# A change to a kernel

A Trainium2 kernel in raw Bass. Each change is traced through the code before it is run; then its result is given, and at the end why.

## The inputs

From the reference program:

~~~python
D_MODEL = 1024
BATCH = 1
SEQ = 256
DEPTH = 2
GRID_W = 64
CTX_LEN = 256
N_MIXERS = 3
CHUNK = 64
EPS = 1e-6
ALPHA = (2 * DEPTH) ** 0.25
BETA = (8 * DEPTH) ** -0.25
M_INNER = 2 * D_MODEL
M_HEADS = 4
M_DV = M_INNER // M_HEADS
M_DQK = M_DV // 2
M_CONV = 3
A_HEADS = 8
A_QLORA = 384
A_KVLORA = 256
A_DNOPE = 128
A_DROPE = 64
A_DV = 128
ROPE_BASE = 10000.0
Q_BLOCK = 128
G_HEADS = 4
G_DK = D_MODEL // (2 * G_HEADS)
G_DV = D_MODEL // G_HEADS
G_RANK = 16
G_TAU = 16.0
FFN_DIM = 2816
FFN_CONV = 3
D_MIX = D_MODEL
N_MIXERS_2 = 4
GROUP_W = D_MIX // N_MIXERS_2
N_PARTS = 10
D_IN = N_PARTS * GROUP_W
CONV_A_K = 31
DIFF_HEADS = 4
DIFF_DQK = GROUP_W // (2 * DIFF_HEADS)
DIFF_DV = 2 * DIFF_DQK
ROPE_HALF = DIFF_DQK // 2
CHUNK_2 = 128
SG_GROUPS = 4
SG_DIM = GROUP_W // SG_GROUPS
CONV_D_K = 3
D_FF = 4 * D_MODEL
_drawn_inputs = setup_inputs
def setup_inputs(seed=0):
    out = dict(first_inputs(seed))
    for name, value in second_inputs(seed + 1).items():
        if name != "x":
            out[name + "_2"] = value
    return out
def setup_inputs(seed=0):
    import zlib
    import numpy as np
    out = dict(_drawn_inputs(seed))
    spreads = {}
    factors = {'ada_b': 3.916,
     'ffn_conv_b': 8.0,
     'm_conv_b': 6.625,
     'm_norm_g': 8.0,
     'a_w_dq': 8.0,
     'a_q_norm': 8.0,
     'a_w_uq': 8.0,
     'a_w_dkv': 4.399,
     'a_kv_norm': 8.0,
     'a_w_ukv': 3.143,
     'a_w_out': 4.073,
     'conv_a_b_2': 8.0,
     'ln_a_g_2': 7.239,
     'ln_a_b_2': 64.0,
     'lam_q1_2': 3.938,
     'lam_k1_2': 5.672,
     'lam_q2_2': 8.0,
     'lam_k2_2': 8.0,
     'subln_g_2': 7.194,
     'sg_ln_g_2': 7.737,
     'sg_ln_b_2': 64.0,
     'sg_b_2': 7.562,
     'norm2_g_2': 3.477}
    for name, (base, spread) in spreads.items():
        noise = np.random.default_rng([zlib.crc32(name.encode()), seed]).standard_normal(out[name].shape)
        drawn = base * np.exp(spread * noise) if base else spread * noise
        out[name] = jnp.asarray(drawn.astype(out[name].dtype))
    for name, factor in factors.items():
        out[name] = (out[name] * factor).astype(out[name].dtype)
    return out
~~~

## The kernel

This version passes the check below. Parts that the changes do not touch are left out, as marked.

~~~python
import math
from contextlib import ExitStack
import numpy as np
import concourse.bass as bass
from concourse import mybir
F32 = mybir.dt.float32
F32R = mybir.dt.float32r
ALU = mybir.AluOpType
ACT = mybir.ActivationFunctionType
AX_X = mybir.AxisListType.X
P = 128
D = 1024
DT = D // P
CTX = 256
T = 512
LAT = slice(CTX, T)
EPS = 1e-6
# ... lines 18 to 31 left out
ADA_PACE = {"og": (1, 1), "up": (0, 1), "v": (1, 1), "qk": (1, 1), "mo": (1, 1), "f1": (0, 1), "z0": (0, 1), "z1": (0, 1),
# ... lines 33 to 35 left out
def rng(full):
    return slice(0, T) if full else LAT
# ... lines 38 to 40 left out
    def __init__(self, name, source, k_tiles, groups, full=True, token_major=False, freed_by="act", row0=0,
                 kc=None):
        self.name, self.source, self.k_tiles, self.groups = name, source, k_tiles, groups
        self.full, self.token_major, self.freed_by, self.row0 = full, token_major, freed_by, row0
        self.width = len(groups[0])
# ... lines 46 to 51 left out
def plan():
# ... lines 53 to 80 left out
        full = l == 0
# ... lines 82 to 106 left out
    for u, (ph, g, c, _, _) in enumerate(units):
        count, every = ADA_PACE.get(ph.name, ADA_PACE.get(ph.name[:2], (1, 2)))
# ... lines 109 to 126 left out
nsq_after = list(np.cumsum([8, 8, 2, 3, 8, 8] + [8, 2, 2, 1, 1, 8] * 2 + [8]).tolist())
# ... lines 128 to 147 left out
def two_stacks(nc, A):
    with ExitStack() as ctx:
# ... lines 150 to 152 left out
        def sem(name):
            if name not in sems:
                sems[name] = ctx.enter_context(nc.semaphore(name))
            return sems[name]
# ... lines 157 to 163 left out
        ones = sb("ones", [P, P])
        ident = sb("ident", [P, P])
# ... lines 166 to 168 left out
        small = sb("small", [P, 64])
# ... lines 170 to 174 left out
        TMP = xv[:, 8 * T:16 * T].rearrange("p (t n) -> p t n", n=T)
        V = xv[:, :].rearrange("p (s e) -> p s e", e=4 * T)
        MEAN, RSTD = TMP[:, 6], TMP[:, 7]
# ... lines 178 to 190 left out
        WD = wgt[:, 0:3072].rearrange("p (d n) -> p d n", d=2)
# ... lines 192 to 247 left out
        PS = ctx.enter_context(nc.psum_tensor("PS", [P, 8, T], F32))
# ... lines 249 to 251 left out
        def SQ(n):
            return TMP[:, 4 + n % 2]
# ... lines 254 to 256 left out
        def _(sp):
# ... lines 258 to 264 left out
            sp.dma_start(crow[:].rearrange("p v k -> p (v k)"), A["crow"][0:1, :].broadcast_to([P, 2 * D])).then_inc(sem("crow_in0"), 16)
# ... lines 266 to 279 left out
        def _(pool):
# ... lines 281 to 317 left out
            pool.dma_start(crow[:].rearrange("p v k -> p (v k)"), A["crow"][1:2, :].broadcast_to([P, 2 * D])).then_inc(sem("crow_in1"), 16)
# ... lines 319 to 327 left out
            for l in range(2):
# ... lines 329 to 331 left out
                for g in range(4):
                    pool.dma_start(sgb[64 * (g % 2):64 * (g % 2) + 64, g // 2, :],
                                   A["sgb"][l, g:g + 1, :].broadcast_to([64, P])).then_inc(sem("mix_in"), 16)
            pool.wait_ge(sem("final"), 8)
# ... lines 336 to 342 stand in the diff
                    for k in range(8):
                        at = m * UNIT + k * P
                        mm = pe.matmul(PS[:, 7, 2 * m:2 * m + 2], xv[:, at:at + P], cond[:, 0, k, :],
                                       start=(k == 0), stop=(k == 7))
                    if m % 2:
                        mm.then_inc(sem("ada_sum"), 1)
                pe.wait_ge(sem("first_scale"), 16)
                for m in range(8, 16):
                    for v in range(2):
                        at = v * UNIT + (m - 8) * P
                        mm = pe.matmul(PS[:, 7, 2 * m + v:2 * m + v + 1], first_acc[:, at:at + P], ones[:, 0:1],
                                       start=True, stop=True)
                    if m % 2:
                        mm.then_inc(sem("ada_sum"), 1)
            def linear(name, hi, lo, ready=(), each=None, behind=None, between=None):
                ph = LIN[name]
                for what, value in ready:
                    pe.wait_ge(sem(what), value)
                r = rng(ph.full)
                for g in range(len(ph.groups)):
                    for c, ks in enumerate(ph.chunks):
                        u = ph.u0 + g * ph.nch + c
                        s = w_slot(u)
                        pe.wait_ge(sem("w_split"), u + 1)
                        for m in range(ph.tpg):
                            t = ph.t0 + g * ph.tpg + m
                            if c == 0 and t >= BANKS:
                                freed, n = TILES[t - BANKS]
                                pe.wait_ge(sem(f"free_{freed}"), n)
                            for kk, k in enumerate(ks):
                                if each and g == 0 and m == 0:
                                    pe.wait_ge(sem(each[0]), each[1] + k + 1)
                                if ph.token_major:
                                    at = slice(kk * ph.width, (kk + 1) * ph.width)
                                    pairs = [(hi(k)[:, m * P:(m + 1) * P], w_hi[:, s, at]),
                                             (hi(k)[:, m * P:(m + 1) * P], w_lo[:, s, at]),
                                             (lo(k)[:, m * P:(m + 1) * P], w_hi[:, s, at])]
                                    out = PS[:, t % BANKS, 0:ph.width]
                                else:
                                    at = slice(kk * ph.width + m * P, kk * ph.width + (m + 1) * P)
                                    pairs = [(w_hi[:, s, at], hi(k)), (w_hi[:, s, at], lo(k)), (w_lo[:, s, at], hi(k))]
                                    out = PS[:, t % BANKS, r]
                                for i, (a, b) in enumerate(pairs):
                                    mm = pe.matmul(out, a, b, start=(k == 0 and i == 0),
                                                   stop=(k == ph.k_tiles - 1 and i == 2))
                            if c == ph.nch - 1:
                                mm.then_inc(sem("tile_done"), 1)
                            elif m == ph.tpg - 1:
                                mm.then_inc(sem("unit_used"), 1)
                        if between:
                            between(g, c)
                    if behind:
                        behind(g)
            def sum_squares(n, bank, cols, lhs, width):
                for i in range(n):
                    if i == 0:
                        if ncall[0] > 0:
                            pe.wait_ge(sem("var"), ncall[0])
                        ncall[0] += 1
                    nsq[0] += 1
# ... lines 403 to 422 stand in the diff
            mx = (lambda k: m_hi[:, k, :], lambda k: m_lo[:, k, :])
            heads = (hs_hi, lambda k: m_lo[:, k, :])
            hx = lambda full: (lambda k: h_hi[:, k, rng(full)], lambda k: h_lo[:, k, rng(full)])
            hid = lambda full: (lambda k: hid_hi[:, k, rng(full)], lambda k: hid_lo[:, k, rng(full)])
            linear("up", *h0, each=("h_lo", 0))
            linear("v", *mx, each=("up_lo", 0))
            def gate_products():
                pe.wait_ge(sem("gate_wlo"), 1)
                for k in range(16):
                    w = slice(k * 16, (k + 1) * 16)
                    for i, (a, b) in enumerate(((gate_hi, m_hi), (gate_hi, m_lo), (gate_lo, m_hi))):
                        mm = pe.matmul(PS[0:16, 4, :], a[:, w], b[:, k, :], start=(k == 0 and i == 0), stop=(k == 15 and i == 2))
                mm.then_inc(sem("gate_mm"), 1)
# ... lines 436 to 441 left out
            def gate_columns():
                pe.wait_ge(sem("gate_m"), 1)
                pe.wait_ge(sem("gate_pre"), 4)
                for i in range(4):
                    for b in range(4):
                        at = 16 * i + 4 * b
                        mm = pe.transpose(PS[:, 4, at:at + 4], gates[:, 2 + i, b * P:(b + 1) * P], ident[0:4, 0:4])
                mm.then_inc(sem("gcol_t"), 1)
# ... lines 450 to 457 left out
            def gate_tile(h, b):
                ph, n = LIN["og"], 4 * h + b
                for c in range(4):
# ... lines 461 to 467 left out
                    for kk in range(2):
                        k, at = 2 * c + kk, slice(kk * T, (kk + 1) * T)
                        tok = slice(b * P, (b + 1) * P)
                        for i, (x, w) in enumerate(((m_hi[:, k, tok], w_hi), (m_hi[:, k, tok], w_lo), (m_hi[:, 8 + k, tok], w_hi))):
                            mm = pe.matmul(PS[:, 6 + n % 2, :], x, w[:, w_slot(u), at],
                                           start=(k == 0 and i == 0), stop=(k == 7 and i == 2))
                    if c < 3 and b == 3:
                        mm.then_inc(sem("unit_used"), 1)
                mm.then_inc(sem("tile_done"), 1)
            def head_scores(h):
# ... lines 478 to 480 left out
                for b in range(4):
                    if h:
                        pe.wait_ge(sem("pv_used"), 4 * h - 4 + (1, 1, 2, 3)[b])
                    bank, cols = score_span(b)
                    for kk in range(2):
                        mm = pe.matmul(PS[:, bank, cols], qk[:, 2 * h + kk, b * P:(b + 1) * P],
                                       qk[:, 8 + 2 * h + kk, 0:CTX if b < 2 else T], start=(kk == 0), stop=(kk == 1))
                    mm.then_inc(sem("scores"), 1)
            def turn_weights(h):
                for b in range(4):
# ... lines 491 to 495 left out
                    for s in range(2 if b < 2 else 4):
                        bank, at = ((4, 5, 3, 3)[s], b * P if s < 2 else (s - 2) * CTX + (b - 2) * P)
                        mm = pe.transpose(PS[:, bank, at:at + P], WD[:, 0, lo + s * P:lo + (s + 1) * P], ident[:])
                mm.then_inc(sem("wt_t"), 1)
            def head_values(h):
                pe.wait_ge(sem("wt"), 3 * (h + 1))
                for b in range(4):
                    n = 2 if b < 2 else 4
                    for s in range(n):
                        at = s * T + b * P if s < 2 else 2 * T + (s - 2) * CTX + (b - 2) * P
                        mm = pe.matmul(PS[:, b, :], WD[:, 1, :][:, at:at + P], V[:, s, h * T:(h + 1) * T],
                                       start=(s == 0), stop=(s == n - 1))
                    mm.then_inc(sem("pv"), 1)
            def turn_heads(h, banks):
# ... lines 510 to 512 left out
                for e in range(4):
                    if e == 3 and h < NH - 1:
                        pe.wait_ge(sem("wraw"), 8 * (h + 2))
                    for b in range(4):
                        mm = pe.transpose(PS[:, banks[e], b * P:(b + 1) * P], gated(h, b)[:, e * P:(e + 1) * P], ident[:])
                    mm.then_inc(sem("hs_t"), 1)
# ... lines 519 to 534 left out
            residual_product("mout", *heads, True, True, ready=[("pv_used", 14)], each=("hs_lo", 0), between=behind_mout)
            def feed_forward(tag, full, n_h):
                mean, n = tag[0] == "f", 11 if tag[0] == "f" else 16
                linear(f"{tag}in0", *hx(full), each=("h_lo", 8 * n_h))
                linear(f"{tag}out0", *hid(full), each=("hid_lo", hid0[tag]))
                linear(f"{tag}in1", *hx(full))
                residual_product(f"{tag}out1", *hid(full), full, mean, each=("hid_lo", hid0[tag] + n))
            feed_forward("f0", True, 1)
# ... lines 543 to 553 stand in the diff
            pe.wait_ge(sem("free_act"), LIN["uqr"].free0 + LIN["uqr"].n_tiles)
            pe.wait_ge(sem("arope_in"), 32)
            for i in range(5):
                src = kr[:, LAT] if i == 4 else qr[:, i, :]
# ... lines 558 to 568 left out
            def mla_values(h):
# ... lines 570 to 572 left out
                for s in range(4):
                    mm = pe.matmul(PS[:, 2 + h % 2, 0:CTX], vm[:, s, h * P:(h + 1) * P],
                                   TMP[:, 2 + s // 2, (s % 2) * CTX:(s % 2 + 1) * CTX], start=(s == 0), stop=(s == 3))
                mm.then_inc(sem("att_o"), 1)
            mla_scores(0)
            for i in range(16):
# ... lines 579 to 583 left out
                for s in range(4):
                    mm = pe.matmul(PS[:, 4 + i % 2, s * P:(s + 1) * P], TMP[:, i % 2, s * P:(s + 1) * P], scale_of(i, 0),
                                   start=True, stop=True)
                mm.then_inc(sem("att_t"), 1)
# ... lines 588 to 590 left out
            residual_product("aout", *hl, False, True, ready=[("o_lo", 8)])
            feed_forward("f1", False, 3)
            item = [16]
# ... lines 594 to 600 stand in the diff
                toks = range(4) if full else range(2, 4)
                def sum_two(first, what):
                    for j in range(2):
                        pe.wait_ge(sem(what), 2 * l + j + 1)
                        mm = pe.matmul(PS[:, 4, r], ones[:], first(j), start=(j == 0), stop=(j == 1))
                    mm.then_inc(sem("xsum"), 1)
                def spatial_gate(g):
                    if g == 3:
                        sum_two(lambda j: z[:, 12 + j, r], "sv_in")
                        pe.wait_ge(sem("lam_prod"), l + 1)
                        pe.matmul(PS[:, 6, 0:2], ones[0:32, :], small[0:32, 48:50], start=True, stop=True)\
                            .then_inc(sem("lam_mm"), 1)
                    if g == 5:
                        sum_squares(2, 5, r, ones[:], n)
                    if g == 6:
                        pe.wait_ge(sem("sv_done"), 2 * (l + 1))
                        pe.wait_ge(sem("lam_exp"), l + 1)
                        for s in toks:
                            for j in range(2):
                                at = (s % 2) * CTX + j * P
                                mm = pe.transpose(PS[:, (6, 4)[s // 2], at:at + P], z[:, 12 + j, s * P:(s + 1) * P], ident[:])
                        mm.then_inc(sem("st_t"), 1)
                    if g == 7:
                        pe.wait_ge(sem("mix_in"), 112 * (l + 1))
                        pe.wait_ge(sem("stok"), l + 1)
                        for j in range(2):
                            for s in toks:
                                for gi in range(2):
                                    c = 2 * j + gi
                                    mm = pe.matmul(PS[64 * gi:64 * gi + 64, 5 + j, s * P:(s + 1) * P],
                                                   stok[:, s, c * 64:(c + 1) * 64], sgw[:, c, :], start=True, stop=True)
                            mm.then_inc(sem("sg_mm"), 1)
# ... lines 633 to 637 left out
                for s in range(4):
                    for j in range(2):
                        mm = pe.transpose(PS[:, 2 + s // 2, (s % 2) * CTX + j * P:(s % 2) * CTX + (j + 1) * P],
                                          z[:, 8 + j, s * P:(s + 1) * P], ident[:])
                    if s % 2:
                        mm.then_inc(sem("vt"), 1)
# ... lines 644 to 648 left out
                pe.wait_ge(sem("var"), ncall[0])
                items = [(h, s) for h in range(4) for s in toks]
                base = item[0]
                def scores(i):
# ... lines 653 to 655 left out
                    for j in range(2):
                        b = 64 * (h % 2) + 32 * j
                        mm = pe.matmul(PS[:, 2 * (i % 2) + j, 0:nk], z[b:b + 32, 4 + h // 2, s * P:(s + 1) * P],
                                       z[b:b + 32, 6 + h // 2, 0:nk], start=True, stop=True)
                    mm.then_inc(sem("att_s"), 1)
                def values(h):
# ... lines 662 to 664 left out
                    for c, nks in ([(slice(0, CTX), 2)] if full else []) + [(LAT, 4)]:
                        for ks in range(nks):
                            mm = pe.matmul(PS[64 * (h % 2):64 * (h % 2) + 64, 6, c], vtok[:, ks, h * 64:(h + 1) * 64],
                                           probs_t[:, ks, c], start=(ks == 0), stop=(ks == nks - 1))
                    mm.then_inc(sem("att_o"), 1)
                scores(0)
                for i, (h, s) in enumerate(items):
# ... lines 672 to 675 left out
                    for ks in range(2 if s < 2 else 4):
                        for j in range(2):
                            mm = pe.matmul(PS[:, 4 + i % 2, ks * P:(ks + 1) * P], probs[:, i % 2, j, ks * P:(ks + 1) * P],
                                           scale_of(i, j), start=(j == 0), stop=(j == 1))
                    mm.then_inc(sem("att_t"), 1)
# ... lines 681 to 684 left out
                for j in range(2):
                    sum_squares(1, 5, r, drot[:, 1, :], n)
                residual_product(f"wo{l}", *hx(full), full, False, ready=[("y_lo", 8 * (l + 1))])
# ... lines 688 to 694 stand in the diff
                    s, w = w_slot(u), A["units_width"][u]
                    act.wait_ge(sem(f"raw_in{s}"), 16 * (u // RING + 1))
                    if u >= RING:
                        act.wait_ge(sem(UNITS[u - RING][3]), UNITS[u - RING][4])
                    act.activation(w_hi[:, s, 0:w], raw[:, s, 0:w], ACT.Copy).then_inc(sem("w_hi"), 1)
                    nsplit[0] += 1
# ... lines 701 to 706 left out
            def only_split(name):
                split_to(LIN[name].u0 + len(LIN[name].groups) * LIN[name].nch + LEAD)
            def square(ap, width):
                if nsq[0] >= 2:
# ... lines 711 to 716 stand in the diff
                act.activation(ap, ap, ACT.Sqrt).then_inc(sem("sd"), 1)
            act.wait_ge(sem("consts_in"), 96)
            act.activation(cond[:].rearrange("p a b c -> p (a b c)"), cond[:].rearrange("p a b c -> p (a b c)"),
# ... lines 720 to 792 left out
            def head_squares(h):
# ... lines 794 to 799 left out
                act.activation(hrs, hrs, ACT.Sqrt).then_inc(sem("hsd"), 1)
# ... lines 801 to 837 left out
            only_split("mout")
            def ln_squares(full, n):
                r = rng(full)
# ... lines 841 to 847 stand in the diff
                for t in range(8):
                    act.wait_ge(sem("xn"), 8 * n + t + 1)
                    act.activation(X[:, t, r], X[:, t, r], ACT.Identity, bias=vec1[:, V1["ln_b"] + col + t:V1["ln_b"] + col + t + 1])\
                        .then_inc(sem("xb"), 1)
                    if n_h is not None and t:
                        hi_tile(n_h, t - 1, full)
                if n_h is not None:
                    hi_tile(n_h, 7, full)
            def hi_tile(n, t, full):
                r = rng(full)
                act.wait_ge(sem("h_made"), 8 * n + t + 1)
                act.activation(h_hi[:, t, r], TMP[:, t % 4, r], ACT.Copy).then_inc(sem("h_hi"), 1)
            def conv_ffn(tag, full):
                r = rng(full)
# ... lines 862 to 895 left out
            def copy_to(aps, full=True):
                def evacuate(i, t):
                    act.wait_ge(sem("tile_done"), t + 1)
                    act.activation(aps(i), PS[:, t % BANKS, rng(full)], ACT.Copy).then_inc(sem("free_act"), 1)
# ... lines 900 to 904 left out
            def c_hi(i):
                act.wait_ge(sem("c_made"), i + 1)
# ... lines 907 to 913 stand in the diff
            for t in range(3):
# ... lines 915 to 921 stand in the diff
            phase("uqn", copy_to(lambda i: qn[:, i, :], False))
            phase("uqr", copy_to(lambda i: qr[:, i, :], False))
# ... lines 924 to 930 left out
            def o_hi(h):
                act.wait_ge(sem("att_o"), h + 1)
                act.activation(h_hi[:, h, LAT], PS[:, 2 + h % 2, 0:CTX], ACT.Copy).then_inc(sem("o_hi"), 1)
            only_split("uqr")
            for i in range(16):
                act.wait_ge(sem("att_nb"), i + 1)
                c = 8 * (i % 2)
                act.activation(TMP[:, i % 2, :], PS[:, i % 2, :], ACT.Exp, bias=small[:, 8 + c:9 + c], scale=MLA_SCALE,
                               accum_out=small[:, 9 + c:10 + c]).then_inc(sem("att_e"), 1)
# ... lines 940 to 945 left out
            only_split("aout")
# ... lines 947 to 949 left out
            def squares_behind(name, full):
                ph, r = LIN[name], rng(full)
                for g in range(5):
                    split_to(ph.u0 + min(g + 1, 4) * ph.nch + LEAD)
                    for t in (2 * g - 2, 2 * g - 1) if g else ():
                        act.wait_ge(sem("free_dve"), ph.free0 + t + 1)
# ... lines 956 to 962 stand in the diff
                        ins = act.activation(h_hi[:, t, c], TMP[:, t % 4, c], ACT.Identity,
                                             bias=mod[:, par, 8 * chunk + t, v:v + 1])
                    ins.then_inc(sem("h_hi"), 1)
            ny, item = [0], [16]
            for l in range(2):
                full = l == 0
                r, n = rng(full), (T if full else CTX)
# ... lines 970 to 978 left out
                def z_tile(i, t):
# ... lines 980 to 992 left out
                    if i == 10:
                        act.wait_ge(sem("lam_mm"), l + 1)
                        act.activation(small[:, 50:52], PS[:, 6, 0:2], ACT.Exp).then_inc(sem("lam_exp"), 1)
# ... lines 996 to 1051 left out
                for i, (h, s) in enumerate(items):
# ... lines 1053 to 1055 left out
                    for j in range(2):
                        ins = act.activation(probs[:, i % 2, j, 0:nk], PS[:, 2 * (i % 2) + j, 0:nk], ACT.Exp,
                                             bias=small[:, c + j:c + j + 1], scale=DIFF_SCALE,
                                             accum_out=small[:, c + 2 + j:c + 3 + j])
# ... lines 1060 to 1067 left out
                for j in range(2):
                    act.wait_ge(sem("ot"), 2 * l + j + 1)
                    square(TMP[:, j, r], n)
                    root(RSTD[:, r])
                for j in (2, 3):
                    y_hi(j)
# ... lines 1074 to 1084 stand in the diff
                    s, w = w_slot(u), A["units_width"][u]
                    dve.wait_ge(sem("w_hi"), u + 1)
                    dve.tensor_tensor(w_lo[:, s, 0:w], raw[:, s, 0:w], w_hi[:, s, 0:w].bitcast(F32), ALU.subtract)\
                        .then_inc(sem("w_split"), 1)
                    nsplit[0] += 1
# ... lines 1090 to 1104 left out
            def chained():
                chain[0] += 1
                return chain[0]
            def phase(name, evacuate):
                ph = LIN[name]
                for g in range(len(ph.groups)):
                    split_to(ph.u0 + (g + 1) * ph.nch + LEAD)
                    for m in range(ph.tpg):
# ... lines 1113 to 1118 stand in the diff
                    nmean[0] += 1
                    dve.wait_ge(sem("xsum"), nmean[0])
                else:
                    dve.wait_ge(sem("sq_used"), nsq_after[nvar[0] - 1])
                dve.tensor_scalar(dst, PS[:, bank, cols], 1.0 / count, EPS, ALU.mult, ALU.add).then_inc(sem("var"), 1)
                dve.wait_ge(sem("sd"), nvar[0])
                dve.reciprocal(dst, dst).then_inc(sem("dve_chain"), 1)
                dve.wait_ge(sem("dve_chain"), chained())
            def mean(count, cols):
                nmean[0] += 1
                dve.wait_ge(sem("xsum"), nmean[0])
                dve.tensor_scalar(MEAN[:, cols], PS[:, 4, cols], 1.0 / count, None, ALU.mult).then_inc(sem("dve_chain"), 1)
                dve.wait_ge(sem("dve_chain"), chained())
            def modulation(layer, lo, hi, nv=2, gains=()):
# ... lines 1133 to 1142 left out
                dve.tensor_tensor(mod[:, par, lo:hi, 0:nv], sums, bias, ALU.add).then_inc(sem("mod_read"), 1)
                nmod[0] += 1
                dve.wait_ge(sem("mod_read"), nmod[0])
                for chunk in (1, 4):
                    if lo <= 8 * chunk < hi:
                        scale = mod[:, par, 8 * chunk:8 * chunk + 8, 0:nv]
                        dve.tensor_scalar(scale, scale, 1.0, None, ALU.add).then_inc(sem("dve_chain"), 1)
                        dve.wait_ge(sem("dve_chain"), chained())
                        if gains:
                            g = gains[chunk // 3]
                            gain = vec2[:, g:g + 8].rearrange("p (m v) -> p m v", v=1).broadcast_to([P, 8, nv])
                            dve.tensor_tensor(scale, scale, gain, ALU.mult).then_inc(sem("dve_chain"), 1)
                            dve.wait_ge(sem("dve_chain"), chained())
# ... lines 1156 to 1189 left out
                    dve.tensor_scalar(dst, src, taps[1], bias, ALU.mult, ALU.add).then_inc(sem("dve_chain"), 1)
                    dve.wait_ge(sem("dve_chain"), chained())
                else:
                    dve.tensor_scalar(dst, src, taps[1], None, ALU.mult).then_inc(sem("dve_chain"), 1)
                    dve.wait_ge(sem("dve_chain"), chained())
                dve.scalar_tensor_tensor(out=d[:, :, 1:], in0=s[:, :, 0:CTX - 1], scalar=taps[0], in1=d[:, :, 1:],
                                         op0=ALU.mult, op1=ALU.add).then_inc(sem("dve_chain"), 1)
                dve.wait_ge(sem("dve_chain"), chained())
# ... lines 1198 to 1202 left out
                    ins.then_inc(sem("dve_chain"), 1)
                    dve.wait_ge(sem("dve_chain"), chained())
# ... lines 1205 to 1237 left out
                dve.tensor_scalar(gates[:, 4:6, :], gates[:, 2:4, :], -1.0, None, ALU.mult).then_inc(sem("dve_chain"), 1)
                dve.wait_ge(sem("dve_chain"), chained())
# ... lines 1240 to 1242 left out
                dve.tensor_scalar(gates[:, 2:4, :], gates[:, 2:4, :], 0.0, None, ALU.min).then_inc(sem("dve_chain"), 1)
                dve.wait_ge(sem("dve_chain"), chained())
                dve.tensor_tensor(gates[:, 2:4, :], gates[:, 2:4, :], gates[:, 4:6, :], ALU.subtract)\
                    .then_inc(sem("dve_chain"), 1)
                dve.wait_ge(sem("dve_chain"), chained())
# ... lines 1248 to 1250 left out
                        dve.tensor_tensor_scan(d, s, s, 0.0, op, ALU.bypass).then_inc(sem("dve_chain"), 1)
                        dve.wait_ge(sem("dve_chain"), chained())
                        return
                    dve.tensor_tensor_scan(d[:, 0:CTX][:, ::-1], s[:, 0:CTX][:, ::-1], s[:, 0:CTX][:, ::-1], 0.0, op, ALU.bypass)\
                        .then_inc(sem("dve_chain"), 1)
                    dve.wait_ge(sem("dve_chain"), chained())
                    dve.tensor_tensor_scan(d[:, LAT][:, ::-1], s[:, LAT][:, ::-1], s[:, LAT][:, ::-1], d[:, 0:1], op, ALU.bypass)\
                        .then_inc(sem("dve_chain"), 1)
                    dve.wait_ge(sem("dve_chain"), chained())
# ... lines 1260 to 1284 left out
            def head_weights(h):
                for i in range(8):
# ... lines 1287 to 1289 left out
                    bank, cols = score_span(b)
# ... lines 1291 to 1298 left out
                    .then_inc(sem("dve_chain"), 1)
                dve.wait_ge(sem("dve_chain"), chained())
                dve.tensor_tensor(den, den, floor[:, :, :, h], ALU.max).then_inc(sem("dve_chain"), 1)
                dve.wait_ge(sem("dve_chain"), chained())
                dve.reciprocal(inv, den).then_inc(sem("inv"), 1)
                dve.wait_ge(sem("inv"), h + 1)
                for b in range(4):
# ... lines 1306 to 1308 left out
                    dve.scalar_tensor_tensor(out=WD[:, 0, lo + first:hi], in0=WD[:, 1, lo + first:hi], scalar=inv[:, 1, b:b + 1],
                                             in1=WD[:, 0, lo + first:hi], op0=ALU.mult, op1=ALU.add).then_inc(sem("wsum"), 1)
            def head_gated(h):
# ... lines 1312 to 1316 left out
                dve.tensor_scalar(hrs, hsq, 1.0 / T, EPS, ALU.mult, ALU.add).then_inc(sem("hvar"), 1)
                dve.wait_ge(sem("hsd"), h + 1)
                dve.reciprocal(hrs, hrs).then_inc(sem("hrs"), 1)
# ... lines 1320 to 1331 left out
            dve.tensor_scalar(X[:, :, :], X[:, :, :], ALPHA, None, ALU.mult).then_inc(sem("dve_chain"), 1)
            dve.wait_ge(sem("dve_chain"), chained())
            nacc = [0]
            def residual(name, full, par, chunk, adds=None):
                r = rng(full)
                sq0 = nsq_after[nvar[0]] - 8
                def add_tile(i):
                    dve.wait_ge(sem("free_dve"), LIN[name].free0 + i + 1)
                    if i > 1:
                        dve.wait_ge(sem("tiles_added"), nacc[0])
                    first = X[:, 0, r] if i == 1 else MEAN[:, r]
                    dve.tensor_tensor(MEAN[:, r], first, X[:, i, r], ALU.add).then_inc(sem("tiles_added"), 1)
                    nacc[0] += 1
                def add_square(i):
                    dve.wait_ge(sem("sq_made"), sq0 + i + 1)
                    if i > 1:
                        dve.wait_ge(sem("sq_used"), sq0 + i)
                    n = r.stop - r.start
                    first = SQ(sq0)[:, 0:n] if i == 1 else RSTD[:, r]
                    dve.tensor_tensor(RSTD[:, r], first, SQ(sq0 + i)[:, 0:n], ALU.add)\
                        .then_inc(sem("sq_used"), 2 if i == 1 else 1)
# ... lines 1353 to 1369 left out
            def h_lo_tile(n, t, full):
                r = rng(full)
# ... lines 1372 to 1374 left out
            def layer_norm(n, full, gcol_at, n_h):
                r = rng(full)
# ... lines 1377 to 1386 stand in the diff
                    h_lo_tile(n_h, 6, full)
                    h_lo_tile(n_h, 7, full)
            def conv_ffn(tag, layer, full):
                r = rng(full)
                dve.wait_ge(sem("h_made"), 16 if full else 32)
                dve.tensor_scalar(X[:, :, r], X[:, :, r], ALPHA, None, ALU.mult).then_inc(sem("dve_chain"), 1)
                dve.wait_ge(sem("dve_chain"), chained())
# ... lines 1394 to 1425 left out
            layer_norm(1, True, 8, 2)
            dve.tensor_scalar(X[:, :, LAT], X[:, :, LAT], ALPHA, None, ALU.mult).then_inc(sem("dve_chain"), 1)
# ... lines 1428 to 1434 stand in the diff
                j = i if i < 2 else i - 2
# ... lines 1436 to 1450 stand in the diff
                only_split(name)
            def rotate(i, n, n0, ap, table, bank):
# ... lines 1453 to 1455 left out
                dve.tensor_tensor(ap, ap, table[:, 0, :], ALU.mult).then_inc(sem("dve_chain"), 1)
                dve.wait_ge(sem("dve_chain"), chained())
                dve.tensor_tensor(ap, ap, tmp, ALU.add).then_inc(sem("roped"), 1)
            for i in range(5):
                rotate(i, 5, 0, kr[:, LAT] if i == 4 else qr[:, i, :], arope, 4)
            dve.wait_ge(sem("roped"), 5)
            def mla_probs(i):
                c = 8 * (i % 2)
                dve.wait_ge(sem("att_e"), i + 1)
                dve.reciprocal(small[:, 11 + c:12 + c], small[:, 9 + c:10 + c]).then_inc(sem("dve_chain"), 1)
                dve.wait_ge(sem("dve_chain"), chained())
# ... lines 1467 to 1472 left out
            for i in range(16):
                c = 8 * (i % 2)
                dve.wait_ge(sem("att_s"), i + 1)
                dve.tensor_reduce(small[:, 10 + c:11 + c], PS[:, i % 2, :], AX_X, ALU.max).then_inc(sem("dve_chain"), 1)
                dve.wait_ge(sem("dve_chain"), chained())
                dve.tensor_scalar(small[:, 8 + c:9 + c], small[:, 10 + c:11 + c], -MLA_SCALE, None, ALU.mult)\
# ... lines 1479 to 1486 left out
            dve.wait_ge(sem("vec2_in"), 16)
            modulation(2, 0, 48, gains=(V2["norm1_g_2"], V2["norm2_g_2"]))
# ... lines 1489 to 1495 stand in the diff
                        ins = dve.scalar_tensor_tensor(out=h_lo[:, t, c], in0=TMP[:, t % 4, c], scalar=scalar(par, chunk, t, v),
                                                       in1=h_hi[:, t, c].bitcast(F32), op0=ALU.add, op1=ALU.subtract)
                    ins.then_inc(sem("h_lo"), 1)
                for t in range(8):
                    if t >= 4:
# ... lines 1501 to 1507 stand in the diff
                lo(7)
            def mlp(tag, full, par):
                r = rng(full)
# ... lines 1511 to 1528 left out
            for l in range(2):
# ... lines 1530 to 1541 left out
                def gated_linear_unit():
                    dve.memset(glu[:].rearrange("p j s n -> p (j s n)"), 0.0).then_inc(sem("dve_chain"), 1)
                    dve.wait_ge(sem("dve_chain"), chained())
# ... lines 1545 to 1548 left out
                    ins.then_inc(sem("dve_chain"), 1)
                    dve.wait_ge(sem("dve_chain"), chained())
# ... lines 1551 to 1576 left out
                            .then_inc(sem("dve_chain"), 1)
                        dve.wait_ge(sem("dve_chain"), chained())
                        dve.tensor_scalar(small[:, 53:54], small[:, 52:53], -lam_init, None, ALU.add).then_inc(sem("lam"), 1)
                        dve.tensor_scalar(small[:, 54:55], col(vec2, V2["subln_g_2"] + l), 1.0 - lam_init, None, ALU.mult)\
                            .then_inc(sem("dve_chain"), 1)
                        dve.wait_ge(sem("dve_chain"), chained())
# ... lines 1583 to 1610 left out
                for j in range(2):
# ... lines 1612 to 1615 left out
                    dve.tensor_tensor(out.rearrange("p (c q) -> p c q", q=P), PS[:, 5 + j, r].rearrange("p (c q) -> p c q", q=P),
                                      bias, ALU.add).then_inc(sem("sg_used"), 1)
# ... lines 1618 to 1620 left out
                for j in range(2):
                    dve.tensor_tensor(conv[:, j, r], conv[:, j, r], RSTD[:, r], ALU.mult).then_inc(sem("conv_n"), 1)
# ... lines 1623 to 1625 left out
                def short_conv(j):
                    out = y_slot()
                    dve.tensor_tensor(z[:, 16 + j, r], z[:, 16 + j, r], z[:, 18 + j, r], ALU.mult)\
                        .then_inc(sem("dve_chain"), 1)
                    dve.wait_ge(sem("dve_chain"), chained())
# ... lines 1631 to 1641 left out
                def probabilities(i):
# ... lines 1643 to 1645 left out
                    dve.reciprocal(small[:, c + 6:c + 8], small[:, c + 2:c + 4]).then_inc(sem("dve_chain"), 1)
                    dve.wait_ge(sem("dve_chain"), chained())
                    dve.tensor_tensor(small[:, c + 7:c + 8], small[:, c + 7:c + 8], small[:, 53:54], ALU.mult)\
                        .then_inc(sem("dve_chain"), 1)
                    dve.wait_ge(sem("dve_chain"), chained())
# ... lines 1651 to 1656 left out
                for i, (h, s) in enumerate(items):
# ... lines 1658 to 1661 left out
                    ins.then_inc(sem("dve_chain"), 1)
                    dve.wait_ge(sem("dve_chain"), chained())
                    dve.tensor_scalar(small[:, c:c + 2], small[:, c + 4:c + 6], -DIFF_SCALE, None, ALU.mult).then_inc(sem("att_nb"), 1)
# ... lines 1665 to 1672 left out
                for j in range(2):
                    rstd(5, 64, r, RSTD[:, r])
                    out = y_slot()
                    dve.scalar_tensor_tensor(out=out, in0=TMP[:, j, r], scalar=small[:, 54:55], in1=RSTD[:, r],
                                             op0=ALU.mult, op1=ALU.mult).then_inc(sem("y_made"), 1)
                    dve.wait_ge(sem("y_made"), 6 * l + 5 + j)
                for j in range(2):
                    y_lo(2 + j, 8 * l + 7 + j)
# ... lines 1681 to 1690 stand in the diff
    return np.ascontiguousarray(np.concatenate([arrays[name].reshape(-1, P) for name, _ in spec]).T)
def rope_tables(blocks, freqs):
    n = len(freqs)
# ... lines 1694 to 1766 left out
~~~

## The check

Each version is built for the chip and then run in the instruction-level simulator with its race detector on. The run must end, and the outputs must be finite and agree with the reference within bounds. A version can fail by a data race, a semaphore race, a deadlock, NaN or inf, wrong values, a read of memory that it has not written, or a refusal by the build. The simulator fills memory that was never written with NaN and refuses most reads of bytes that still belong to an earlier tile.

## Change 1, to the kernel above

~~~diff
--- before.py
+++ after.py
@@ -336,7 +336,7 @@
             pool.dma_start(A["out"], X[:, :, LAT]).then_inc(sem("out_done"), 16)
         @block.tensor
         def _(pe):
-            nsq, ncall, nacc = [0], [0], [0]
+            nsq, ncall, nacc, nspread = [0], [0], [0], [0]
             def first_modulation():
                 for m in range(8):
                     pe.wait_ge(sem(f"ada0_in{m // 2}"), 16)
@@ -403,20 +403,38 @@
                     pe.wait_ge(sem("sq_made"), nsq[0])
                     pe.matmul(PS[:, bank, cols], lhs, SQ(nsq[0] - 1)[:, 0:width], start=(i == 0), stop=(i == n - 1))\
                         .then_inc(sem("sq_used"), 1)
+            def token_squares(n, width):
+                if ncall[0] > 0:
+                    pe.wait_ge(sem("var"), ncall[0])
+                ncall[0] += 1
+                for i in range(n):
+                    nsq[0] += 1
+                    pe.wait_ge(sem("sq_made"), nsq[0])
+                    for j in range(width // P):
+                        mm = pe.matmul(PS[:, 5, j:j + 1], SQ(nsq[0] - 1)[:, j * P:(j + 1) * P], ones[:, 0:1],
+                                       start=(i == 0 and j == 0), stop=(i == n - 1 and j == width // P - 1))
+                    mm.then_inc(sem("sq_used"), 1)
+            def spread(cols, width):
+                nspread[0] += 1
+                pe.wait_ge(sem("diag"), nspread[0])
+                pe.matmul(PS[:, 7, cols], ones[:], RSTD[:, 0:width], start=True, stop=True).then_inc(sem("spread"), 1)
             def residual_product(name, hi, lo, full, mean, **more):
-                r = rng(full)
+                r, width = rng(full), T if full else CTX
                 linear(name, hi, lo, **more)
                 if mean:
                     nacc[0] += 7
                     pe.wait_ge(sem("tiles_added"), nacc[0])
                     pe.matmul(PS[:, 4, r], ones[:], MEAN[:, r], start=True, stop=True).then_inc(sem("xsum"), 1)
-                    sum_squares(8, 5, r, ones[:], T if full else CTX)
+                    token_squares(8, width)
                 else:
                     pe.wait_ge(sem("var"), ncall[0])
                     ncall[0] += 1
                     nsq[0] += 8
                     pe.wait_ge(sem("sq_used"), nsq[0])
-                    pe.matmul(PS[:, 5, r], ones[:], RSTD[:, r], start=True, stop=True).then_inc(sem("xsum"), 1)
+                    for j in range(width // P):
+                        mm = pe.matmul(PS[:, 5, j:j + 1], RSTD[:, r][:, j * P:(j + 1) * P], ones[:, 0:1], start=True, stop=True)
+                    mm.then_inc(sem("xsum"), 1)
+                spread(r, width)
             pe.wait_ge(sem("cond"), 1)
             first_modulation()
             h0 = (lambda k: h0_hi[:, k, :], lambda k: h0_lo[:, k, :])
@@ -543,11 +561,11 @@
             hl = (lambda k: h_hi[:, k, LAT], lambda k: h_lo[:, k, LAT])
             linear("dkv", *hx(True), each=("h_lo", 16))
             linear("dkr", *hx(True))
-            sum_squares(2, 5, slice(0, T), ones[:], T)
-            linear("dq", *hl)
+            token_squares(2, T)
+            linear("dq", *hl, behind=lambda g: spread(slice(0, T), T) if g == 0 else None)
             ckv_x = (lambda k: ckv_hi[:, k, :], lambda k: ckv_lo[:, k, :])
-            sum_squares(3, 5, slice(0, CTX), ones[:], CTX)
-            linear("ukn", *ckv_x, ready=[("c_lo", 2)])
+            token_squares(3, CTX)
+            linear("ukn", *ckv_x, ready=[("c_lo", 2)], behind=lambda g: spread(slice(0, CTX), CTX) if g == 0 else None)
             linear("ukv", *ckv_x)
             linear("uqn", lambda k: cq_hi[:, k, :], lambda k: cq_lo[:, k, :], ready=[("c_lo", 5)])
             linear("uqr", lambda k: cq_hi[:, k, :], lambda k: cq_lo[:, k, :])
@@ -594,7 +612,8 @@
             for l in range(2):
                 full = l == 0
                 if l == 0:
-                    sum_squares(8, 5, slice(0, T), ones[:], T)
+                    token_squares(8, T)
+                    spread(slice(0, T), T)
                 linear(f"kv{l}", *hx(True), each=("h_lo", 8 * (4 + 2 * l)))
                 r, n = rng(full), (T if full else CTX)
                 z0 = LIN[f"z{l}"].free0
@@ -688,7 +707,7 @@
                 feed_forward(f"g{l}", full, 5 + 2 * l)
         @block.scalar
         def _(act):
-            nsplit, nsq, nsd, chain = [0], [0], [0], [0]
+            nsplit, nsq, nsd, nwarm = [0], [0], [0], [0]
             def split_to(n):
                 while nsplit[0] < min(n, len(UNITS)):
                     u = nsplit[0]
@@ -711,6 +730,13 @@
                     act.wait_ge(sem("sq_used"), nsq[0] - 1)
                 act.activation(SQ(nsq[0])[:, 0:width], ap, ACT.Square).then_inc(sem("sq_made"), 1)
                 nsq[0] += 1
+            def warm_root():
+                nwarm[0] += 1
+                if nwarm[0] > 1:
+                    act.wait_ge(sem("warm"), nwarm[0] - 1)
+                act.activation(small[:, 36:37], ones[:, 0:1], ACT.Sqrt).then_inc(sem("warm"), 1)
+            def root_columns(n):
+                root(small[:, 24:24 + n])
             def root(ap):
                 nsd[0] += 1
                 act.wait_ge(sem("var"), nsd[0])
@@ -841,7 +867,8 @@
                 for t in range(8):
                     act.wait_ge(sem("xc"), 8 * n + t + 1)
                     square(X[:, t, r], T if full else CTX)
-                root(RSTD[:, r])
+                warm_root()
+                root_columns(4 if full else 2)
             def layer_norm(n, full, col, n_h):
                 ln_squares(full, n)
                 r = rng(full)
@@ -907,7 +934,8 @@
                 dst, src = (ckv_hi[:, i, :], ckv[:, i, :]) if i < 2 else (cq_hi[:, i - 2, :], cq[:, i - 2, :])
                 act.activation(dst, src, ACT.Copy).then_inc(sem("c_hi"), 1)
             phase("dkr", copy_to(lambda i: kr[:, :]))
-            root(RSTD)
+            warm_root()
+            root_columns(4)
             c_hi(0)
             c_hi(1)
             phase("dq", copy_to(lambda i: cq[:, i, :], False))
@@ -915,7 +943,7 @@
                 act.wait_ge(sem("free_act"), LIN["dq"].free0 + t + 1)
                 square(cq[:, t, :], CTX)
             phase("ukn", copy_to(lambda i: kn[:, i, :]))
-            root(MEAN[:, 0:CTX])
+            root_columns(2)
             for i in (2, 3, 4):
                 c_hi(i)
             phase("ukv", copy_to(lambda i: vm[:, i % 4, (i // 4) * T:(i // 4 + 1) * T]))
@@ -956,7 +984,8 @@
                         square(X[:, t, r], T if full else CTX)
             def rms(n_h, full, chunk, par):
                 r = rng(full)
-                root(RSTD[:, r])
+                warm_root()
+                root_columns(4 if full else 2)
                 for t in range(8):
                     act.wait_ge(sem("h_made"), 8 * n_h + t + 1)
                     for i, (c, v) in enumerate(halves(full)):
@@ -1074,11 +1103,13 @@
                 squares_behind(f"wo{l}", full)
                 rms(5 + 2 * l, full, 3, l)
                 mlp(f"g{l}", full)
-            root(RSTD[:, LAT])
+            warm_root()
+            root_columns(2)
         @block.vector
         def _(dve):
             nstep = [0]
             nsplit, nvar, chain, nmean, ny, natt, nmod = [0], [0], [0], [0], [0], [0], [0]
+            nspread = [0]
             def split_to(n):
                 while nsplit[0] < min(n, len(UNITS)):
                     u = nsplit[0]
@@ -1113,6 +1144,25 @@
                         evacuate(g * ph.tpg + m, ph.t0 + g * ph.tpg + m)
             def only_split(name):
                 split_to(LIN[name].u0 + len(LIN[name].groups) * LIN[name].nch + LEAD)
+            def spread_rstd(count, width, added=False):
+                nvar[0] += 1
+                nspread[0] += 1
+                n = width // P
+                if added:
+                    nmean[0] += 1
+                    dve.wait_ge(sem("xsum"), nmean[0])
+                else:
+                    dve.wait_ge(sem("sq_used"), nsq_after[nvar[0] - 1])
+                var = small[:, 24:24 + n]
+                dve.tensor_scalar(var, PS[:, 5, 0:n], 1.0 / count, EPS, ALU.mult, ALU.add).then_inc(sem("var"), 1)
+                dve.wait_ge(sem("sd"), nvar[0])
+                dve.reciprocal(var, var).then_inc(sem("dve_chain"), 1)
+                dve.wait_ge(sem("dve_chain"), chained())
+                dve.tensor_tensor(RSTD[:, 0:width].rearrange("p (b q) -> p b q", q=P),
+                                  ident[:].rearrange("p (b q) -> p b q", b=1).broadcast_to([P, n, P]),
+                                  var.rearrange("p (b q) -> p b q", q=1).broadcast_to([P, n, P]), ALU.mult)\
+                    .then_inc(sem("diag"), 1)
+                dve.wait_ge(sem("spread"), nspread[0])
             def rstd(bank, count, cols, dst, added=False):
                 nvar[0] += 1
                 if added:
@@ -1377,10 +1427,10 @@
                 mean(D, r)
                 for t in range(8):
                     dve.tensor_tensor(X[:, t, r], X[:, t, r], MEAN[:, r], ALU.subtract).then_inc(sem("xc"), 1)
-                rstd(5, D, r, RSTD[:, r])
+                spread_rstd(D, T if full else CTX)
                 for t in range(8):
                     dve.scalar_tensor_tensor(out=X[:, t, r], in0=X[:, t, r], scalar=col(vec1, V1["ln_g"] + gcol_at + t),
-                                             in1=RSTD[:, r], op0=ALU.mult, op1=ALU.mult).then_inc(sem("xn"), 1)
+                                             in1=PS[:, 7, r], op0=ALU.mult, op1=ALU.mult).then_inc(sem("xn"), 1)
                     if n_h is not None and t > 1:
                         h_lo_tile(n_h, t - 2, full)
                 if n_h is not None:
@@ -1428,7 +1478,7 @@
             dve.wait_ge(sem("dve_chain"), chained())
             only_split("dkv")
             only_split("dkr")
-            rstd(5, CTX, slice(0, T), RSTD)
+            spread_rstd(CTX, T)
             def c_lo(i):
                 dve.wait_ge(sem("c_hi"), i + 1)
                 dst, src, hi = (ckv_lo, ckv, ckv_hi) if i < 2 else (cq_lo, cq, cq_hi)
@@ -1436,15 +1486,15 @@
                 dve.tensor_tensor(dst[:, j, :], src[:, j, :], hi[:, j, :].bitcast(F32), ALU.subtract).then_inc(sem("c_lo"), 1)
             for t in range(2):
                 dve.scalar_tensor_tensor(out=ckv[:, t, :], in0=ckv[:, t, :], scalar=col(vec1, V1["a_kv_norm"] + t),
-                                         in1=RSTD, op0=ALU.mult, op1=ALU.mult).then_inc(sem("c_made"), 1)
+                                         in1=PS[:, 7, :], op0=ALU.mult, op1=ALU.mult).then_inc(sem("c_made"), 1)
             c_lo(0)
             c_lo(1)
             only_split("dq")
             only_split("ukn")
-            rstd(5, 3 * P, slice(0, CTX), MEAN[:, 0:CTX])
+            spread_rstd(3 * P, CTX)
             for t in range(3):
                 dve.scalar_tensor_tensor(out=cq[:, t, :], in0=cq[:, t, :], scalar=col(vec1, V1["a_q_norm"] + t),
-                                         in1=MEAN[:, 0:CTX], op0=ALU.mult, op1=ALU.mult).then_inc(sem("c_made"), 1)
+                                         in1=PS[:, 7, 0:CTX], op0=ALU.mult, op1=ALU.mult).then_inc(sem("c_made"), 1)
             for i in (2, 3, 4):
                 c_lo(i)
             for name in ("ukv", "uqn", "uqr"):
@@ -1489,7 +1539,7 @@
             layer_norm(3, False, 24, None)
             def rms(n_h, full, par, chunk):
                 r = rng(full)
-                rstd(5, D, r, RSTD[:, r], added=n_h > 4)
+                spread_rstd(D, T if full else CTX, added=n_h > 4)
                 def lo(t):
                     dve.wait_ge(sem("h_hi"), 8 * n_h + t + 1)
                     for c, v in halves(full):
@@ -1501,7 +1551,7 @@
                         dve.wait_ge(sem("h_lo"), 8 * n_h + t - 3)
                     for c, v in halves(full):
                         ins = dve.scalar_tensor_tensor(out=TMP[:, t % 4, c], in0=X[:, t, c], scalar=scalar(par, chunk + 1, t, v),
-                                                       in1=RSTD[:, c], op0=ALU.mult, op1=ALU.mult)
+                                                       in1=PS[:, 7, c], op0=ALU.mult, op1=ALU.mult)
                     ins.then_inc(sem("h_made"), 1)
                     if t:
                         lo(t - 1)
@@ -1681,10 +1731,10 @@
                 residual(f"wo{l}", full, l, 2, "squares")
                 rms(5 + 2 * l, full, l, 3)
                 mlp(f"g{l}", full, l)
-            rstd(5, D, LAT, RSTD[:, LAT], added=True)
+            spread_rstd(D, CTX, added=True)
             for t in range(8):
                 dve.scalar_tensor_tensor(out=X[:, t, LAT], in0=X[:, t, LAT], scalar=col(vec2, V2["final_g_2"] + t),
-                                         in1=RSTD[:, LAT], op0=ALU.mult, op1=ALU.mult).then_inc(sem("final"), 1)
+                                         in1=PS[:, 7, LAT], op0=ALU.mult, op1=ALU.mult).then_inc(sem("final"), 1)
 def tiles_of(a):
     return np.ascontiguousarray(a.T.reshape(-1, P, a.shape[0]).transpose(1, 0, 2))
 def columns_of(arrays, spec):
~~~

### Trace

1. Hunks in order.
 - PE counters: adds `nspread`.
 - PE helpers: `token_squares` writes `PS[:, 5, j:j+1]` with semaphores `sq_made`, `sq_used`, `var`. `spread` waits on `diag`, reads `RSTD[:, 0:width]`, writes `PS[:, 7, cols]` and increments `spread`. `residual_product` uses both.
 - PE MLA part: `token_squares(2, T)` before `dq`, with a spread behind group 0 of `dq`. `token_squares(3, CTX)` before `ukn`, with a spread behind group 0 of `ukn`.
 - PE second model: `token_squares(8, T)` and a spread before `kv0`.
 - ACT: `warm_root` writes `small[:, 36:37]` (semaphore `warm`), and `root_columns(n)` works on `small[:, 24:24+n]`. Roots in `ln_squares`, after `dkr`, after `ukn`, in `rms` and at the end become column roots.
 - DVE: `spread_rstd` uses `small[:, 24:24+n]`, `RSTD`, `diag` and `spread`. Consumers now read `PS[:, 7, ...]` instead of `RSTD` or `MEAN`.

2. `token_squares` flags. For n=8, width=512: i=0, j=0 has start=True and clears the bits of bank 5 in all four quadrants. j=1..3 have start=False on clear bits and overwrite. At i=1 all four columns add; at i=7, j=3 the stop flag is set. Could j=1 add to stale data? The Trainium skill's PSUM page says `first_mm` clears the whole 2 KiB bank over the written quadrants, so it overwrites. Closed. The matmul has SQ columns as the stationary [128,128] operand and `ones[:, 0:1]` as moving, giving one sum per token in partition q, column j. `sq_used` rises by one per tile as before, so `nsq_after` still holds.

3. Spread algebra. `diag` sets RSTD[p, b*128+q] = ident[p,q] * var[p,b]. Then ones^T times that gives in every partition the value var[q,b] at column b*128+q. That is the token's reciprocal root. For full=False, width 256 lands in `PS[:, 7, LAT]`, and readers use `PS[:, 7, r]` with r = LAT. For `cq` both sides use 0:CTX. Values agree.

4. The accumulated branch (full=False): matmuls read `RSTD[:, LAT]`, increment `xsum`, and DVE waits on it before writing var. The diagonal goes into RSTD[:, 0:256] only after that. For full=True the same wait orders the overwrite. The reader of bank 5 is DVE, and PE's next use waits for `var`. Closed on printed lines.

5. On the printed lines bank 7 otherwise holds the first modulation and the `og` tiles (`PS[:, 6 + n % 2, :]`), whose reads precede `mout`. `DVE` operands: one PSUM tensor per instruction (`in1=PS[:, 7, r]`, `in0` in SBUF), which meets the one-PSUM-input rule. The modulation sums used later and the owners of `small` columns 24..27 and 36 are left out; they are not judged here.

6. First layer norm order. PE: xsum, `token_squares`, then `spread` waits on `diag` 1. DVE: `mean` waits on xsum, writes xc, then `spread_rstd` waits on `sq_used`, increments `var`. ACT: squares after xc, `warm_root`, `root` waits on `var`, increments `sd`. DVE: reciprocal, `diag`, waits on `spread`. PE has nothing in between. It progresses, and the two later `feed_forward` norms and the `kv0` one have the same shape.

7. `dq` place. PE must finish group 0 of `dq` before `spread`. ACT runs `phase("dkr")`, `warm_root()`, `root_columns(4)`, and only afterwards `phase("dq")`. DVE runs `only_split("dkr")` then `spread_rstd(CTX, T)`. Does group 0 of `dq` need something ACT or DVE gives later? Weights are split to the end of `dkr` plus LEAD units; LEAD and `dq`'s chunk count are left out. Banks: at most three `dq` tiles, and with four banks their predecessors belong to earlier products. The ACT root does not depend on any `dq` tile. No cycle is shown here.

8. `ukn` place. PE:
 `linear("ukn", *ckv_x, ready=[("c_lo", 2)], behind=lambda g: spread(slice(0, CTX), CTX) if g == 0 else None)`.
 `behind(g)` is called inside `for g in range(len(ph.groups))`, so the spread stands after group 0 and before group 1. It executes `pe.wait_ge(sem("diag"), nspread[0])`.
 DVE increments that `diag` in `spread_rstd(3 * P, CTX)` after `dve.wait_ge(sem("sd"), nvar[0])`.
 ACT increments that `sd` in `root_columns(2)`, printed after
 `phase("ukn", copy_to(lambda i: kn[:, i, :]))`.
 Here, unlike at `dq`, the ACT root stands after the whole phase that PE is in the middle of. `copy_to` does `act.wait_ge(sem("tile_done"), t + 1)` for each tile, so ACT reaches the root only when the last `ukn` tile is done.

9. Is there a group 1 in `ukn`? `kn` holds 8 heads of 128 rows, so 8 tiles. `group` lines are left out. Bounds from printed lines: `PS` has 8 banks and banks 4 and 5 hold statistics while `PS[:, t % BANKS]` tiles run; bank 5 sums for `cq` are pending exactly during `ukn`, so BANKS is at most 5, and the attention code's use of 0..3 suggests 4. In `linear`, a chunk visits all `tpg` tiles before the next chunk. One group of 8 tiles would need width 1024 times two k-tiles, 2048 columns in one unit, or two chunks with eight tiles open in at most five banks; the latter would wait for the freeing of a tile not yet finished. The first contradicts the unit size of 1024 implied by `at = m * UNIT + k * P` for m up to 7 in `xv` of 8192 columns, and by `og`'s two k-tiles of 512. So `ukn` has at least two groups, most likely two of 4 tiles with one chunk each.

10. Run by hand with two groups of four. PE finishes tiles 0..3 and waits for `diag` 5 or so. ACT copies tiles 0..3 into `kn[:, 0..3]`, splits ahead, then waits for `tile_done` of tile 4. DVE has incremented `var` and waits for `sd`. PE cannot issue tile 4, because it stands at `diag`. PE waits on DVE, DVE on ACT, ACT on PE. In the old code PE ran straight through `ukn`, then ACT reached `root(MEAN[:, 0:CTX])`; there was no PE wait in the middle.

11. Remaining places. `warm_root` waits on its own previous increment, which always precedes it. The last spread, in `residual_product("g1out1", ...)` or similar, pairs with the final `spread_rstd(D, CTX, added=True)`. These add no cycle.

12. Forecast: the cycle at `ukn` is met on every schedule once `ukn` has more than one group, which the bank and unit sizes force. It ranks above the unseen uses of bank 7 and `small` columns, which are merely possible. The run should stop with PE at `diag`, DVE at `sd` and ACT at `tile_done`.

Verdict before the run: it deadlocks (chance of passing: 7 in 100).

### Result

The version deadlocked.

~~~text
DeadlockException: Deadlock detected!
simulate(): machine quiescent with 30 timeline(s) still parked — deadlock:
  core 0 I-1474: parked on SemWait { wait: SyncWait { sync_type: semaphore, id: 135, ant_name: Some("xb"), wait_mode: sem_ge_imm, wait_value: Some(17), wait_reg: None }, receive_overhead_ns: 35 }
  core 0 I-15981: parked on SemWait { wait: SyncWait { sync_type: semaphore, id: 128, ant_name: Some("tile_done"), wait_mode: sem_ge_imm, wait_value: Some(143), wait_reg: None }, receive_overhead_ns: 8 }
[cut]
~~~

## Trying a fix

Steps 8 to 10 found this cycle. ACT's likely wait, `tile_done` 143, fits the fifth `ukn` tile; `xb` 17, the third layer norm's first increment, was never reached. The rest is cut. PE's `spread` must follow every `ukn` group, leaving ACT's order untouched.

~~~diff
--- before.py
+++ after.py
@@ -566,5 +566,6 @@
             ckv_x = (lambda k: ckv_hi[:, k, :], lambda k: ckv_lo[:, k, :])
             token_squares(3, CTX)
-            linear("ukn", *ckv_x, ready=[("c_lo", 2)], behind=lambda g: spread(slice(0, CTX), CTX) if g == 0 else None)
+            linear("ukn", *ckv_x, ready=[("c_lo", 2)])
+            spread(slice(0, CTX), CTX)
             linear("ukv", *ckv_x)
             linear("uqn", lambda k: cq_hi[:, k, :], lambda k: cq_lo[:, k, :], ready=[("c_lo", 5)])
~~~

PE can now finish every `ukn` tile, so ACT can reach `root_columns(2)`, DVE can increment `diag`, and PE then spreads before `ukv`. Waiting there needs splits ahead of `ukn`'s end to depend only on units already used, which is likely. The `dq` spread appears to have been passed. Left-out uses of bank 7 or of `small` columns 24 to 27 and 36 could still show a second fault, but a pass is more probable. Chance of passing: 77 in 100.

The patched version passed the check.

The pass confirms the cure: no PE wait for `diag` stands inside `ukn`; the patched version was not run on a chip. It gives up overlapping this `spread` with later `ukn` groups, and PE waits before `ukv`. "must follow every `ukn` group" holds only with ACT's order kept: a `root_columns(2)` before `phase("ukn", ...)`, with DVE's split order adjusted, could likely serve too. The tile count and the splits ahead rested on left-out lines.

## Why change 1 failed

The deciding rule comes from the code: each engine meets its waits in program order, so a wait inside a product may not depend on a step that another engine takes only after draining that product. Before the change PE ran through `ukn` without such a wait, and that protected ACT's late root. A chip would hang too: the Trainium skill's page on debugging hangs names an unsatisfiable set of semaphore waits as a cause.

The trace in hindsight. The forecast was right. Steps 8 to 10 decided it.

Step 4 is false in "The accumulated branch (full=False)": the branch is chosen by `mean`. `aout` has `full` False and `mean` True, and `wo0` has `full` True and `mean` False.

Step 10's "`diag` 5 or so" is off by one: by the printed `nspread` calls (`mout`, `f0out1`, the two MLA ones) the value is 4. Its "there was no PE wait in the middle" is too broad: `linear` waits for `w_split` in every chunk and for `free_` before reusing a bank. What the old code lacked there was a wait that depends on ACT's root after `ukn`.

Step 9 inferred the group count and the unit size because those lines are left out. The value 143 supports two groups of four, by a count with layouts partly inferred. Step 7's doubt about `dq` and step 5's doubts about bank 7 and the `small` columns are settled for the simulator by the patched version.

To carry over. When a wait is inserted between groups of a matmul product, follow its producer chain back through every engine and check that no link stands after a phase that drains that same product. When a link is moved, check the weight-split waits ahead of it too.
